# A change to a kernel

A Trainium2 kernel in raw Bass. Each change is traced through the code before it is run; then its result is given, and at the end why.

## The inputs

From the reference program:

~~~python
D_MODEL = 1024
BATCH = 1
SEQ = 1024
DEPTH = 1
DEC_BATCH = 8
DEC_SEQ = 1
PAST_LEN = 1024
PAGE_SIZE = 128
MIX_WIDTH = D_MODEL
HEAD_DIM = 64
CONV_A_WIDTH = MIX_WIDTH // 4
CONV_A_KERNEL = 31
H_DELTA = (3 * MIX_WIDTH) // (8 * HEAD_DIM)
H_FOX = (3 * MIX_WIDTH) // (8 * HEAD_DIM)
DELTA_WIDTH = H_DELTA * HEAD_DIM
FOX_WIDTH = H_FOX * HEAD_DIM
SHORT_CONV = 4
DELTA_CHUNK = 64
Q_BLOCK = 128
FORGET_BIAS_INIT = 2.0
D_FF = ((-(-8 * D_MODEL // 3) + 255) // 256) * 256
SPLITS = [
    CONV_A_WIDTH,
    2 * CONV_A_WIDTH,
    2 * CONV_A_WIDTH + 3 * DELTA_WIDTH,
    2 * CONV_A_WIDTH + 4 * DELTA_WIDTH,
    2 * CONV_A_WIDTH + 4 * DELTA_WIDTH + H_DELTA,
    2 * CONV_A_WIDTH + 4 * DELTA_WIDTH + 2 * H_DELTA,
    2 * CONV_A_WIDTH + 4 * DELTA_WIDTH + 2 * H_DELTA + 3 * FOX_WIDTH,
]
N_IN = SPLITS[-1] + H_FOX
kernel_name = 'hymba_conformer_gdn_fox_step'
~~~

The reference program's inputs, by name, type and shape:

~~~text
x_prompt: float32 [1, 1024, 1024]
x_sample: float32 [8, 1, 1024]
cache_k: float32 [1, 80, 128, 6, 64]
cache_v: float32 [1, 80, 128, 6, 64]
cache_logf: float32 [1, 80, 128, 6]
page_table: int32 [8, 8]
state_conv_a: float32 [1, 8, 30, 256]
state_conv_b: float32 [1, 8, 3, 1152]
state_delta: float32 [1, 8, 6, 64, 64]
w_in: float32 [1, 1024, 3218]
conv_a_w: float32 [1, 31, 256]
conv_a_b: float32 [1, 256]
ln_a_g: float32 [1, 256]
ln_a_b: float32 [1, 256]
conv_b_w: float32 [1, 4, 1152]
a_log: float32 [1, 6]
dt_bias: float32 [1, 6]
norm_b_g: float32 [1, 64]
f_bias: float32 [1, 6]
w_out: float32 [1, 1024, 1024]
g_pre_mix: float32 [1, 1024]
g_post_mix: float32 [1, 1024]
g_pre_ffn: float32 [1, 1024]
g_post_ffn: float32 [1, 1024]
w_gate: float32 [1, 1024, 2816]
w_up: float32 [1, 1024, 2816]
w_down: float32 [1, 2816, 1024]
~~~

## The kernel

This version passes the check below. Parts that the changes do not touch are left out, as marked.

~~~python
from contextlib import ExitStack
import concourse.bass as bass
import numpy as np
from concourse import mybir
F32 = mybir.dt.float32
F32R = mybir.dt.float32r
I32 = mybir.dt.int32
ALU = mybir.AluOpType
ACT = mybir.ActivationFunctionType
AX_X = mybir.AxisListType.X
P = 128
D = 1024
SEQ = 1024
NS = 8
T = SEQ + NS
KD = D // P
# ... lines 17 to 20 left out
HD = 64
H = 6
PAIRS = H // 2
DW = H * HD
# ... lines 25 to 29 left out
NC = SEQ // P
# ... lines 31 to 37 left out
NV = DW + 3 * H
FIRST_TILES = COL_BETA // P
QC_TILES = 2 * DW // P
NPROJ = FIRST_TILES + QC_TILES
T_A, T_GATE, T_QB, T_KB, T_VB, T_Z, T_QC, T_KC = 0, 2, 4, 7, 10, 13, 16, 19
# ... lines 43 to 53 left out
O_PROJ = O_VTOK + 9 * NV * 4 + 24
O_H = O_PROJ + NPROJ * T * 4
O_W = O_H + 2 * KD * T * 4
O_END = 229344
COLS = KD * T * 4
# ... lines 59 to 72 left out
def semaphores(nc, ctx, *names):
    got = [nc.alloc_semaphore(n) for n in names]
    ctx.own.extend(got)
    return got
def constants(nc, m):
    off = O_CONST
# ... lines 79 to 112 left out
    assert off <= O_VTOK, off
def fox_sample_tensors(nc, m):
    at = nc.alloc_sbuf_tensor_at
# ... lines 116 to 121 left out
    off = past + 288
    assert off + 192 + PAIRS * NS * 2 * 4 <= O_END
# ... lines 124 to 129 left out
def first_delta_tensors(nc, m):
    tile = [P, 2 * PAIRS, HD]
    size = 2 * PAIRS * HD * 4
    at = nc.alloc_sbuf_tensor_at
# ... lines 134 to 142 left out
    assert 5 * size <= (T_GATE - T_A) * T * 4
    m.d_far = O_W + 2 * size
    assert 2 * size <= 4096 and 2 * size <= T * 4
def output_weights(nc, m):
    at = nc.alloc_sbuf_tensor_at
    far = O_H + COLS
# ... lines 149 to 152 left out
    assert lo_at[in_first - 1] + 4096 <= O_END and lo_at[KD - 1] + 4096 <= O_H
    assert lo_at[3] + 4096 <= O_FOX
# ... lines 155 to 166 left out
def load_rows(eng, m, c, to, signal):
    for e in range(2):
        src = m.rows_dram[e, :, c].unsqueeze(0).broadcast_to([HD, 2, 2 * PAIRS * HD])
        eng.dma_start(to[e * HD:(e + 1) * HD].rearrange("p k n t -> p k (n t)"), src).then_inc(signal, 16)
# ... lines 171 to 173 left out
class RowNorm:
    def __init__(self, nc, ctx, tag, off):
        at = nc.alloc_sbuf_tensor_at
        self.sums, self.mean, self.root, self.work = [
            at(f"{tag}_{t}", [P, NC + 1], F32, offset=off + n * 64) for n, t in enumerate(("sums", "mean", "root", "work"))]
        self.squared, self.with_eps, self.rooted, self.inverted, self.chain = semaphores(
            nc, ctx, *[f"{tag}_{n}" for n in ("squared", "with_eps", "rooted", "inverted", "chain")])
        self.steps = 0
    def square(self, act, src, junk, c, n):
        act.activation(junk, src, ACT.Square, accum_out=self.sums[0:n, c:c + 1]).then_inc(self.squared, 1)
# ... lines 184 to 228 left out
        at = nc.alloc_sbuf_tensor_at
        self.raw = [at(f"{tag}_raw{s}", [P, KD, P], F32, offset=off + s * 4096) for s in range(2)]
        self.lo = [at(f"{tag}_wlo{s}", [P, KD, P], F32R, offset=off + s * 4096) for s in range(2)]
        self.hi = [at(f"{tag}_whi{s}", [P, KD, P], F32R, offset=off + 8192 + s * 4096) for s in range(2)]
        self.end = off + 16384
def load_norm_rows(nc, m, h_hi, h_lo):
# ... lines 235 to 242 stand in the diff
        w_lo = at("wv_lo", [P, KD, NV], F32R, offset=off + 2 * KD * NV * 4)
        off += 3 * KD * NV * 4
        g_rows = at("ld_g_rows", [P, D], F32, offset=off)
        x = [at(f"ld_x{s}", [P, D], F32, offset=off + 4096 + s * 4096) for s in range(4)]
# ... lines 247 to 250 left out
        assert off + 34048 <= O_H
        ring = WeightRing(nc, ctx, "in", O_W)
        next_in = [nc.alloc_semaphore(f"in_w_in{s}") for s in range(2)]
        ps_t = [ctx.enter_context(nc.psum_tensor(f"ld_ps_t{s}", [P, KD, P], F32)) for s in range(2)]
        ps = ctx.enter_context(nc.psum_tensor("ps_rows", [P, 4, 512], F32))
        (ident_in, g_in, const_in, params_in, gate_cols_in, w_hi_cut, w_lo_cut, scaled, turned, hi_done, lo_done, multiplied, copied,
         cleared, cols_turned, cols_done, warm, next_cut) = semaphores(
             nc, ctx, "ident_in", "ld_g_in", "const_in", "params_in", "wv_gate_cols_in", "wv_hi_cut", "wv_lo_cut", "ld_scaled",
# ... lines 259 to 271 stand in the diff
                load(0)
                sp.dma_start(g_rows[:], m.g_pre_mix[0:1, :].to_broadcast([P, D])).then_inc(g_in, 16)
                sp.dma_start(m.ident[:], m.tables[0]).then_inc(ident_in, 16)
                sp.dma_start(raw[:, :, DW + H:NV], w[:, :, COL_BETA:COL_QC]).then_inc(gate_cols_in, 16)
                for k in range(KD):
# ... lines 277 to 280 left out
                    load(c)
                for s in range(2):
                    sp.dma_start(ring.raw[s][:], w[:, :, s * P:(s + 1) * P]).then_inc(next_in[s], 16)
                sp.wait_ge(const_in, 17 * 16)
            @block.gpsimd
# ... lines 286 to 291 stand in the diff
                    pool.dma_start(rows_a[r:r + KD, :], v.rearrange("l (k p) -> (l k) p", p=P)).then_inc(params_in, 16)
                for v, r in ((m.conv_a_b, CONV_A_B), (m.ln_a_g, LN_G), (m.ln_a_b, LN_B)):
                    pool.dma_start(rows_a[r:r + 2, :], v.rearrange("l (k p) -> (l k) p", p=P)).then_inc(params_in, 16)
                pool.dma_start(rows_a[CONV_A_W:N_COLS_A, :],
                               m.conv_a_w.rearrange("l w (k p) -> (l w k) p", p=P)).then_inc(params_in, 16)
# ... lines 297 to 308 left out
                for n, t in enumerate((m.eye64, m.keep64)):
                    pool.dma_start(t[:], m.tables[9 + n, :, HD:P]).then_inc(const_in, 16)
                pool.wait_ge(cleared, 2)
# ... lines 312 to 314 left out
            def _(act):
                def square(c):
                    n = rows_of(c)
                    act.wait_ge(x_in[c % 4], 16 * (c // 4 + 1))
                    if c >= 3:
                        act.wait_ge(turned, c - 2)
                    norm.square(act, x[c % 4][0:n], xs[c % 3][0:n], c, n)
                    norm.take_root(act, c, c, n)
                def turn(c):
# ... lines 324 to 335 stand in the diff
                    act.wait_ge(w_in[k], 16)
                    act.copy(w_hi[:, k], raw[:, k]).then_inc(w_hi_cut, 1)
                square(0)
                act.wait_ge(gate_cols_in, 16)
                for k in range(4):
# ... lines 341 to 347 left out
                for c in range(1, tiles):
                    if c + 1 < tiles:
                        square(c + 1)
                    turn(c)
                    if c >= 2:
# ... lines 353 to 359 stand in the diff
                def scale(c):
                    n = rows_of(c)
                    norm.take_mean(dve, c, n)
                    norm.invert(dve, c, c, n)
                    dve.wait_ge(norm.inverted, c + 1)
                    if c == 0:
                        dve.wait_ge(g_in, 16)
                    dve.scalar_tensor_tensor(out=xs[c % 3][0:n], in0=x[c % 4][0:n], scalar=norm.factor(c, n),
                                             in1=g_rows[0:n], op0=ALU.mult, op1=ALU.mult).then_inc(scaled, 1)
                def turn(c):
                    n = rows_of(c)
# ... lines 371 to 376 stand in the diff
                def cut_low(k):
                    dve.wait_ge(w_hi_cut, k + 1)
                    dve.tensor_tensor(w_lo[:, k], raw[:, k], w_hi[:, k].bitcast(F32), ALU.subtract).then_inc(w_lo_cut, 1)
                scale(0)
                for k in range(4):
# ... lines 382 to 385 left out
                scale(1)
                for k in (6, 7):
                    cut_low(k)
                for c in range(1, tiles):
# ... lines 390 to 395 stand in the diff
                dve.tensor_copy(m.cols_a[:], ps_t[1][:, 0, 0:N_COLS_A]).then_inc(cols_done, 1)
                dve.tensor_copy(m.cols_b[:], ps_t[1][:, 1, 0:N_COLS_B]).then_inc(cols_done, 1)
            @block.tensor
            def _(pe):
                def turn(c):
                    n = rows_of(c)
                    pe.wait_ge(scaled, c + 1)
                    if c >= 2:
                        pe.wait_ge(lo_done, c - 1)
                    for k in range(KD):
                        last = pe.transpose(ps_t[c % 2][:, k, 0:n], xs[c % 3][0:n, k * P:(k + 1) * P], m.ident[0:n, 0:n])
                    last.then_inc(turned, 1)
                def multiply(c, blocks):
                    n = rows_of(c)
                    pe.wait_ge(lo_done, c + 1)
                    if c >= 4:
                        pe.wait_ge(copied, c - 3)
                    for k in blocks:
                        if c == 0:
                            pe.wait_ge(w_lo_cut, k + 1)
                        hi, lo = h_hi[:, k, tokens(c)], h_lo[:, k, tokens(c)]
                        for i, (a, b) in enumerate(((hi, w_hi), (hi, w_lo), (lo, w_hi))):
                            last = pe.matmul(ps[0:n, c % 4, 0:NV], a, b[:, k], start=(k == 0 and i == 0),
# ... lines 419 to 424 stand in the diff
                turn(1)
                multiply(0, range(4, KD))
                for c in range(1, tiles):
                    if c + 1 < tiles:
                        turn(c + 1)
                    if c == tiles - 1:
                        pe.wait_ge(params_in, 15 * 16)
                        pe.wait_ge(lo_done, tiles - 1)
# ... lines 433 to 439 stand in the diff
        at = nc.alloc_sbuf_tensor_at
        ring, w_in = begun
        ctx.own.extend(w_in)
        w = m.w_in[0].rearrange("(k p) n -> p k n", p=P)
        order = list(range(T_Z)) + [T_QC + j for j in range(PAIRS)] + [T_KC + j for j in range(PAIRS)] + [
            T_Z + j for j in range(PAIRS)]
        N = len(order)
        column = lambda s: order[s] * P if order[s] < FIRST_TILES else COL_QC + (order[s] - FIRST_TILES) * P
# ... lines 448 to 450 left out
        chunk = lambda c: slice(c * P, (c + 1) * P) if c < NC else slice(T - P, T)
        class Place:
            def __init__(self, start, end):
                self.at, self.end = start, end
            def __call__(self, name, shape):
# ... lines 456 to 460 left out
                assert self.at <= self.end, name
# ... lines 462 to 469 left out
        in_k = Place(of_tile(T_KC), O_H)
# ... lines 471 to 487 left out
        assert in_a.at <= of_tile(T_A) + 4 * 2 * NS * (KA - 1) + 4 * NS * NPAGE * H
# ... lines 489 to 502 left out
        main = [ctx.enter_context(nc.psum_tensor(f"pc_main{s}", [P, NG, 512], F32)) for s in range(2)]
        side = [ctx.enter_context(nc.psum_tensor(f"pc_side{s}", [P, 512], F32)) for s in range(2)]
        (w_hi, w_lo, multiplied, act_out, conv_links, b_conv, b_raw, silu_done, squared, u_done, zeroed, a_conv,
         a_samples, b_samples, states_in, sum_rooted, sum_inverted, a_squared, a_eps, a_rooted,
         a_inverted, a_centred, a_scaled, filled, emptied_dve, emptied_act, chain, stored, a_stored, b_stored) = semaphores(
             nc, ctx, *["pc_" + n for n in (
                 "w_hi", "w_lo", "multiplied", "act_out", "conv_links", "b_conv", "b_raw", "silu_done", "squared", "u_done",
# ... lines 510 to 512 left out
        k_stored = semaphores(nc, ctx, *[f"pc_k_stored{b0}" for b0 in range(2)])
        args, exps, ones, logs, gates_done, later_summed, own_done, k_own_stored, gates_stored, inv_hi, head_cut = semaphores(
            nc, ctx, *["gt_" + n for n in ("args", "exps", "ones", "logs", "done", "later_summed", "own_done", "k_own_stored", "stored", "inv_hi", "head_cut")])
        cum_exps, beta_exp_done = semaphores(nc, ctx, "gt_cum_exps", "gt_beta_exp")
        (first_kept, first_argued, first_decayed, first_scaled, first_q_exp, first_qd, first_lower, first_qk, first_chosen,
         first_t_done) = semaphores(nc, ctx, *["d0_" + n for n in (
# ... lines 519 to 521 left out
        group = lambda g: slice(g * TG, (g + 1) * TG)
# ... lines 523 to 526 left out
        raw_gates = m.vtok[:, :, DW:NV]
# ... lines 528 to 555 left out
        number = {what: n for n, what in enumerate(side_work)}
# ... lines 557 to 565 left out
        with nc.Block() as block:
            @block.sync
            def _(sp):
# ... lines 569 to 574 left out
                sp.dma_start(m.o_v_p[0, 0].rearrange("(c p) h d -> p c (h d)", p=P), m.vtok[:, 0:NC, 0:DW]).then_inc(
                    stored, 16)
                sp.dma_start(m.o_v_s[0, :, 0].rearrange("b h d -> b (h d)"), m.vtok[0:NS, NC, 0:DW]).then_inc(
# ... lines 578 to 586 left out
                sp.wait_ge(multiplied, 21)
# ... lines 588 to 638 left out
            def _(pe):
                def fill(n):
# ... lines 641 to 644 left out
                    if kind == "own_v":
                        for j in range(PAIRS):
                            last = pe.transpose(bank[:, j * NS:(j + 1) * NS], m.vtok[0:NS, NC, j * P:(j + 1) * P],
# ... lines 648 to 723 left out
                    elif kind == "cums":
                        wait_emptied(pe, number["gates",])
                        for n0, table in enumerate((m.block_cumul, m.block_later, m.head_ones)):
# ... lines 727 to 735 left out
                    elif kind == "c_rows":
                        wait_emptied(pe, number["c_sum",])
                        wait_emptied(pe, number["cums",])
                        for n0, t in enumerate((neg_c[:].rearrange("p h t -> p (h t)"), m.cums[:].rearrange("p c n -> p (c n)"),
                                                m.gb[:, 1].rearrange("p c b i -> p (c b i)"))):
                            last = pe.transpose(bank[0:H * NC, n0 * P:(n0 + 1) * P], t, m.ident[:])
                    elif kind == "gram":
                        b, = what
                        wait_emptied(pe, number["spread", 2 * PAIRS - 1, NG - 1])
                        for i in range(PAIRS):
                            for e in range(2):
                                rows, cols = slice(e * HD, (e + 1) * HD), slice(b * HD, (b + 1) * HD)
# ... lines 748 to 765 left out
                for s in range(N):
                    if s > 0:
                        pe.wait_ge(w_lo, s)
                    if s >= 2:
                        wait_taken(pe, s - 2)
                    for k in range(KD):
                        for n, (a, c) in enumerate(((ring.hi, h_hi), (ring.hi, h_lo), (ring.lo, h_hi))):
# ... lines 773 to 775 left out
                        if k == KD - 1:
                            last.then_inc(multiplied, 1)
# ... lines 778 to 780 left out
            def _(act):
                def cut(s):
                    act.wait_ge(w_in[s % 2], 16 * (s // 2 + 1))
                    if s >= 2:
                        act.wait_ge(multiplied, s - 1)
                    act.copy(ring.hi[s % 2][:], ring.raw[s % 2][:]).then_inc(w_hi, 1)
                def take(s):
                    act.wait_ge(multiplied, s + 1)
                    t = order[s]
# ... lines 790 to 839 left out
                for s in range(1, N):
                    if s + 1 < N:
                        act.wait_ge(multiplied, s)
# ... lines 843 to 922 left out
            def _(dve):
# ... lines 924 to 928 left out
                def cut(s):
                    dve.wait_ge(w_hi, s)
                    dve.tensor_tensor(ring.lo[s % 2][:], ring.raw[s % 2][:], ring.hi[s % 2][:].bitcast(F32),
                                      ALU.subtract).then_inc(w_lo, 1)
# ... lines 933 to 950 left out
                def conv(s):
                    j = s - CONV[0]
                    ps, tile = main[s % 2], m.proj[:, T_QB + j]
# ... lines 954 to 958 left out
                    dve.wait_ge(multiplied, s + 1)
                    dve.tensor_copy(raw_b[:, j], ps[:, 2, SEQ - KB + 1 - 2 * TG:TG]).then_inc(b_raw, 1)
                    link(dve.tensor_scalar(out, ps[:, :, 0:TG], w_b(j, 3), None, ALU.mult))
                    for n, tap in enumerate((2, 1, 0)):
                        back = n + 1
                        dve.scalar_tensor_tensor(out=out[:, 1:NG, 0:back], in0=ps[:, 0:NG - 1, TG - back:TG],
                                                 scalar=w_b(j, tap), in1=out[:, 1:NG, 0:back], op0=ALU.mult, op1=ALU.add)
                        link(dve.scalar_tensor_tensor(out=out[:, :, back:TG], in0=ps[:, :, 0:TG - back],
                                                      scalar=w_b(j, tap), in1=out[:, :, back:TG], op0=ALU.mult,
                                                      op1=ALU.add))
                    last = dve.scalar_tensor_tensor(out=tile[:, SEQ:T], in0=ps[:, 2, SEQ - 2 * TG:TG], scalar=w_b(j, 3),
# ... lines 970 to 979 left out
                def lower_inverse(g):
                    bank, n = empty("inv", g), 512 if g < 2 else NS
                    dve.wait_ge(inv_hi, g + 1)
                    cols = slice(g * 512, g * 512 + n)
# ... lines 984 to 1020 left out
                for s in range(1, N):
# ... lines 1022 to 1047 left out
                    if s == 20:
                        for g in range(NG):
                            bank, n = empty("a_spread", g), 512 if g < 2 else NS
                            cols = slice(g * 512, g * 512 + n)
# ... lines 1052 to 1093 left out
                    elif s in (16, 17):
                        tap_some(4)
                        assert s == 16 or done[0] == 2 * KA, done
# ... lines 1097 to 1122 left out
                    if s == 21:
                        dve.wait_ge(first_scaled, 1)
                        dve.wait_ge(multiplied, s)
# ... lines 1126 to 1137 left out
def delta_rule(nc, m):
    with Phase(nc) as ctx:
        at = nc.alloc_sbuf_tensor_at
        W = 2 * PAIRS * HD
        spaces = [[O_H + KD * T * 4, O_W], [m.d_far, O_TAIL_KV], [m.d_near, O_PROJ + T_QB * T * 4]]
# ... lines 1143 to 1168 left out
        ps = ctx.enter_context(nc.psum_tensor("dl_ps", [P, 8, 512], F32))
        heads = lambda b: ps[:, b, 0:W].rearrange("p (n t) -> p n t", n=2 * PAIRS)
        stage = (4, 5)
        update, out = 6, 7
        half = lambda e: slice(e * HD, (e + 1) * HD)
# ... lines 1174 to 1180 left out
        (state_zero, keep_ready, qd_ready, diff_added, gram_done, rows_done, uw_done, ws_done, s_done,
         o_done, q_spread, q_exp_done, decay_done, u_copied, w_copied, o_copied, q_copied,
         beta_decayed, lt_done, qk_done, ke_done, kd_done, vb_done, v_new_done, s_added, keys_used,
         first_masked, tt_init, q_zeroed, q_high, q_low) = semaphores(nc, ctx, *["dl_" + n for n in names])
        slot_names = ("x_done", "tt_done", "x_copied", "t_added", "t_turned")
        x_done, tt_done, x_copied, t_added, t_turned = [
            semaphores(nc, ctx, *[f"dl_{n}{s}" for s in range(2)]) for n in slot_names]
        keys_in = semaphores(nc, ctx, *[f"dl_keys_in{p}" for p in range(3)])
        scored = semaphores(nc, ctx, *[f"dl_scored{p}" for p in range(3)])
        tokens = lambda c, n: slice(c * P + n // PAIRS * HD, c * P + n // PAIRS * HD + HD)
# ... lines 1191 to 1195 left out
        with nc.Block() as block:
# ... lines 1197 to 1218 left out
            def _(act):
# ... lines 1220 to 1223 left out
                def copy_query(c):
# ... lines 1225 to 1227 left out
                    act.copy(q_rows[:], ps[:, 2 * (c % 2) + 1, 0:DW]).then_inc(q_copied, 1)
# ... lines 1229 to 1246 left out
                def copy_out(c):
                    act.wait_ge(o_done, 2 * c + 2)
                    act.copy(m.yT[:, 2:2 + PAIRS, c * P:(c + 1) * P].rearrange("p i (b t) -> p i b t", b=2),
                             ps[:, out, 0:W].rearrange("p (b i t) -> p i b t", b=2, i=PAIRS)).then_inc(o_copied, 1)
# ... lines 1251 to 1340 left out
            def _(dve):
# ... lines 1342 to 1370 left out
                def new_values(c, b):
# ... lines 1372 to 1376 left out
                    part = ps[:, update, 0:PAIRS * HD].rearrange("p (i d) -> p i d", i=PAIRS)
                    dve.tensor_tensor(v_new[:], u[:, b * PAIRS:(b + 1) * PAIRS], part, ALU.add).then_inc(v_new_done, 1)
                def new_state(c, b):
# ... lines 1380 to 1383 left out
                    for i in range(PAIRS):
                        k = b * PAIRS + i
                        last = dve.scalar_tensor_tensor(out=m.state[:, i], in0=m.state[:, i],
                                                        scalar=m.exps[:, 2, c, k:k + 1],
                                                        in1=ps[:, update, i * HD:(i + 1) * HD], op0=ALU.mult, op1=ALU.add)
                    last.then_inc(s_added, 1)
                grams = ps[:, stage[0]:stage[1] + 1, 0:W].rearrange("p b (i k t) -> p b i k t", i=PAIRS, k=2)
# ... lines 1391 to 1463 left out
            def _(pe):
# ... lines 1465 to 1488 left out
                def spread_query(c):
                    pe.wait_ge(q_low, 1)
                    j, e = divmod(c, 2)
                    pe.matmul(ps[:, 2 * (c % 2) + 1, 0:DW], m.head_hl[:, j, e * HD:e * HD + 1].to_broadcast([P, P]),
                              q_hl[:], start=True, stop=True).then_inc(q_spread, 1)
                def gram(c):
# ... lines 1495 to 1500 left out
                    for n, e in pair_up:
                        i = n % PAIRS
                        into = ps[half(e), stage[n // PAIRS], i * P:(i + 1) * P].rearrange("p (k t) -> p k t", k=2)
                        last = pe.matmul(into, m.proj[half(e), T_KB + i, tokens(c, n)],
                                         m.proj[half(e), T_QB + i:T_KB + i + 1:T_KB - T_QB, tokens(c, n)], start=True,
                                         stop=True)
                    last.then_inc(gram_done, 1)
                def turn_rows(c):
# ... lines 1509 to 1513 left out
                    for bank, t in zip(stage, (T_KB, T_VB)):
                        for n, e in pair_up:
                            last = pe.matmul(heads(bank)[half(e), n], m.proj[half(e), t + n % PAIRS, tokens(c, n)],
# ... lines 1517 to 1529 left out
                def from_state(c, b):
# ... lines 1531 to 1535 left out
                    for i in range(PAIRS):
                        for e in range(2):
                            last = pe.matmul(ps[half(e), update, i * HD:(i + 1) * HD], neg_w[half(e), b * PAIRS + i],
# ... lines 1539 to 1548 left out
                def from_values(c, b):
                    pe.wait_ge(v_new_done, 2 * c + b + 1)
                    for i in range(PAIRS):
                        for e in range(2):
                            last = pe.matmul(ps[half(e), update, i * HD:(i + 1) * HD], kd[c % 2][half(e), b * PAIRS + i],
# ... lines 1554 to 1600 left out
def attend(nc, m):
    with Phase(nc) as ctx:
        at = nc.alloc_sbuf_tensor_at
        off = O_H + KD * T * 4
# ... lines 1605 to 1625 left out
        assert off <= O_H + KD * T * 4 + KD * D * 4 + 4096, off
# ... lines 1627 to 1629 left out
        off = shared
# ... lines 1631 to 1637 left out
        assert off <= O_TAIL_KV, off
        off = O_TAIL_KV + 2 * SEQ * 4
# ... lines 1640 to 1643 left out
        assert off <= O_FOX - 2560, off
        off = O_FOX - 2560
        hl = [put(f"hl{s}", [P, 512], F32R) for s in range(2)]
        sq_last = put("sq_last", [P, PAIRS, P])
        assert off <= O_FOX + 2 * NS * NPAGE * H * 4, off
        assert 2 * ROOM * DW * 4 == 3 * KV_BYTES
# ... lines 1650 to 1653 left out
        assert 3 * KV_BYTES + 4 * NC * P * 4 <= T_Z * T * 4
        ps = ctx.enter_context(nc.psum_tensor("at_ps", [P, 8, 512], F32))
        scores_of = lambda e: ps[:, 2 * e:2 * e + 2].rearrange("p b n -> p (b n)")
        bank_of = lambda n: ps[:, (4, 5, 7)[n % 3]]
        out = ps[:, 6, 0:P]
        half = lambda e: slice(e * HD, (e + 1) * HD)
        flat = lambda t: t.rearrange("p b g h -> p (b g h)")
        last_chunk = slice(T - P, T)
        wide = lambda g: slice(g * 512, (g + 1) * 512)
        (s_done, masked, maxed, exp_done, filled, emptied_dve, emptied_act, pv_done, y_done, p_padded, sample_mixed,
         qkv_copied, inv_done) = semaphores(
# ... lines 1665 to 1667 left out
        (states_in, ab_ready, keys_ready, logf_added, peaked, diag_done, shifted, p_done, den_summed, dx_used, decayed,
         stored, squared, small_ready, rooted, inverted, hl_zeroed, hi_done, chain, topped, den_chain, gated) = semaphores(
             nc, ctx, *["as_" + n for n in (
                 "states_in", "ab_ready", "keys_ready", "logf_added", "peaked", "diag_done", "shifted", "p_done",
                 "den_summed", "dx_used", "decayed", "stored", "squared", "small_ready", "rooted", "inverted", "hl_zeroed",
                 "hi_done", "chain", "topped", "den_chain", "gated")])
        values_in = semaphores(nc, ctx, *[f"as_values_in{s}" for s in range(2)])
        bias_in = [m.first_bias_in] + semaphores(nc, ctx, "at_bias_in1", "at_bias_in2")
# ... lines 1676 to 1712 left out
        for u, (j, i) in enumerate(units):
# ... lines 1714 to 1730 left out
        place = {w: n for n, w in enumerate(items)}
# ... lines 1732 to 1738 left out
        with nc.Block() as block:
            @block.sync
            def _(sp):
                def load_values(n):
                    s, r = PIECES[n]
                    for k, g in enumerate(PARTS[r]):
# ... lines 1745 to 1822 left out
            def _(pe):
# ... lines 1824 to 1835 left out
                def fill(n):
# ... lines 1837 to 1901 left out
                    elif kind == "inv":
                        g = what[1]
                        pe.wait_ge(inverted, 1)
                        for k, c in enumerate(range(4 * g, min(4 * g + 4, NC + 1))):
# ... lines 1906 to 1924 left out
                    elif kind == "values":
# ... lines 1926 to 1931 left out
                        for k, g in enumerate(PARTS[r]):
# ... lines 1933 to 1942 left out
                def values(u):
# ... lines 1944 to 1948 left out
                    for b in range(i + 1):
                        for e in range(2):
                            last = pe.matmul(out[half(e)], m.vtok[:, b, j * P + e * HD:j * P + (e + 1) * HD],
# ... lines 1952 to 1976 left out
            def _(act):
# ... lines 1978 to 1982 left out
                def empty(n):
# ... lines 1984 to 1995 left out
                    elif kind == "o":
                        cols = slice(SEQ + NS // 2 * what[1], SEQ + NS // 2 * (what[1] + 1))
# ... lines 1998 to 2010 left out
                def cut_high(what):
# ... lines 2012 to 2015 left out
                    if what == ("inv", 2):
                        act.copy(hl_of(what)[0:count, 0:NS], bank_of(n)[0:count, P - NS:P]).then_inc(hi_done, 1)
                    else:
                        act.copy(hl_of(what)[0:count], bank_of(n)[0:count]).then_inc(hi_done, 1)
# ... lines 2020 to 2059 left out
            def _(dve):
# ... lines 2061 to 2087 left out
                def empty(n):
# ... lines 2089 to 2129 left out
                    elif kind in HL:
                        dve.wait_ge(hi_done, hl_blocks.index(what) + 1)
# ... lines 2132 to 2194 left out
def mix_and_feed(nc, m):
    with Phase(nc) as ctx:
        at = nc.alloc_sbuf_tensor_at
        tiles = NC + 1
        chunk_at = (NC,) + tuple(range(NC))
        rows_of = lambda c: P if c < NC else NS
        tokens = lambda c: slice(c * P, c * P + rows_of(c))
        rows_at = lambda p: rows_of(chunk_at[p])
        tokens_at = lambda p: tokens(chunk_at[p])
        group = lambda g: slice(g * TG, (g + 1) * TG)
# ... lines 2205 to 2207 left out
        KH = KD // 2
        BLOCK = KH * TH * 4
        STAT = KH * P * 4
        near, next_to, mid, far = O_PROJ, O_PROJ + COLS, O_PROJ + 2 * COLS, O_H + COLS
# ... lines 2212 to 2219 left out
        y_lo = at("mo_y_lo", [P, KD, T], F32R, offset=O_H)
        h2 = at("h2", [P, KD, T], F32, offset=O_H)
        h2_lo = at("h2_lo", [P, KD, T], F32R, offset=O_H)
        o_hi, o_raw, o_lo, o_in, o_hi_cut, o_lo_cut = m.o_hi, m.o_raw, m.o_lo, m.o_in, m.o_hi_cut, m.o_lo_cut
        low, high = slice(0, KH), slice(KH, KD)
        first, second = slice(0, TH), slice(TH, T)
        own_hi = at("h2_own_hi", [P, KD, TH], F32R, offset=next_to)
        own_lo = at("h2_own_lo", [P, KD, TH], F32R, offset=next_to + 2 * BLOCK)
        t1_hi, t3_hi, t4_hi, b22_hi, t2_hi, t2_lo = [
            at(f"h2_{n}", [P, KH, TH], F32R, offset=far + k * BLOCK)
            for k, n in enumerate(("t1_hi", "t3_hi", "t4_hi", "b22_hi", "t2_hi", "t2_lo"))]
# ... lines 2231 to 2234 left out
        raw = [at(f"ff_raw{s}", [P, 2, KD, P], F32, offset=o) for s, o in enumerate((O_CONST + 512, near + 8 * STAT))]
        w_hi = [at(f"ff_w_hi{s}", [P, KH, P], F32R, offset=near + 2 * s * STAT) for s in range(4)]
        w_lo = [at(f"ff_w_lo{s}", [P, KH, P], F32R, offset=near + (2 * s + 1) * STAT) for s in range(4)]
        off = near + 8 * STAT + 8192
# ... lines 2239 to 2242 left out
        assert off + 4 * 2080 <= next_to
# ... lines 2244 to 2248 left out
        assert far + 6 * BLOCK + 8256 <= O_END and mid + 16384 + 8256 <= O_H and 512 + 8192 <= 9472
# ... lines 2250 to 2258 left out
        assert kept + 16512 <= far + 6 * BLOCK
# ... lines 2260 to 2264 left out
        blocks = [[at(f"ff_a{n}_{k}", [P, KH * P], F32, offset=o) for k, o in enumerate(offsets)]
                  for n, offsets in ((11, a11_at), (12, a12_at), (21, a21_at), (22, a22_at))]
        a11, a12, a21, a22 = blocks
        last_hi = [at(f"ff_last_hi{k}", [P, KH * P], F32R, offset=o) for k, o in enumerate(a11_at)]
        last_lo = [at(f"ff_last_lo{k}", [P, KH * P], F32R, offset=o) for k, o in enumerate(a22_at)]
        p_at = [m_at[2], m_at[3], m_at[0], m_at[1], s_at[2], s_at[3], s_at[0], s_at[1]]
        p_hi = [at(f"ff_p_hi{s}", [P, 260], F32R, offset=o) for s, o in enumerate(p_at)]
        p_raw = [at(f"ff_p_raw{s}", [P, 260], F32, offset=o + 2048) for s, o in enumerate(p_at)]
        p_lo = [at(f"ff_p_lo{s}", [P, 260], F32R, offset=o + 2048) for s, o in enumerate(p_at)]
        acc = at("ff_acc", [P, KD, T], F32, offset=O_H)
# ... lines 2275 to 2278 left out
        junk = [at(f"ff_junk{s}", [P, D], F32, offset=o) for s, o in enumerate((a21_at[8], O_VTOK))]
        ff_g = at("ff_g", [P, D], F32, offset=O_VTOK + 4096)
        ps = ctx.enter_context(nc.psum_tensor("mf_ps", [P, 8, 512], F32))
        bank = lambda b: ps[:, b]
        rows_banks = lambda p: slice(2, 4) if p % 2 == 0 else slice(0, 2)
        turn_banks = lambda p: slice(6, 8) if p % 2 == 0 and p < tiles - 1 else slice(4, 6)
        wide = lambda b, n: ps[0:n, b].rearrange("p b n -> p (b n)")
        halves = lambda t: t.rearrange("p (a n) -> p a n", a=2)
        columns = lambda b: ps[:, b].rearrange("p b (k t) -> p (b k) t", k=4)
        end_banks = lambda t: slice(4 + 2 * (t % 2), 6 + 2 * (t % 2))
        tasks = [(0, 1), (1, 1), (0, 2), (1, 2), (0, 6), (0, 7), (0, 5), (1, 7), (0, 4), (0, 3), (1, 6), (1, 5), (1, 4),
                 (1, 3)] + [(u, n) for u in range(2, NF) for n in (1, 6, 2, 7, 5, 4, 3)]
        place = {task: q for q, task in enumerate(tasks)}
# ... lines 2292 to 2295 left out
        banks_of = lambda u, n: slice(first_bank(u, n), first_bank(u, n) + 2)
        in_ps = lambda u, n: ps[:, banks_of(u, n), 0:TQ]
# ... lines 2298 to 2313 left out
        columns_of = lambda j: (slice(256, TH), slice(0, 256))[pass_of(j)]
# ... lines 2315 to 2322 left out
        in_banks = lambda n: ps[:, 2 * n:2 * n + 2, 0:TQ]
# ... lines 2324 to 2328 left out
        known = [slice(0, 252), slice(252, 380)]
        tail = slice(380, TH)
        early = slice(0, 380)
        other = lambda j: slice(TH + j.start, TH + j.stop)
        (mix_g_in, ff_g_in, y_hi_cut, y_lo_cut, mixed, scaled, x1_done, h_done, turned, h2_done,
         own_hi_cut, own_lo_cut, t13_done, tail_done, t2_done, t4_done, moving_hi, moving_lo, b22_lo_cut) = semaphores(
# ... lines 2335 to 2338 left out
        x_in = semaphores(nc, ctx, *[f"mo_x_in{s}" for s in range(2)])
        x1_stored = semaphores(nc, ctx, *[f"mo_x1_stored{s}" for s in range(2)])
        early_summed = nc.alloc_semaphore("ff_early_summed")
        (sum_ready, w_hi_cut, w_lo_cut, multiplied, s1_done, u2_done, u3_done, c11_gated, c11_hidden, c22_done, c21_done,
         c12_done, gated, hidden, step_hi, step_lo, down_done, added, end_turned, end_scaled, sums_set, summed_pool,
         summed_dve, stored, t_summed, t_stored, s3_done, s2_done, s1_sum_done, s4_done, last_hi_cut, last_lo_cut, copied,
         u3_summed, c22_summed) = semaphores(
             nc, ctx, *["ff_" + n for n in (
                 "sum_ready", "w_hi_cut", "w_lo_cut", "multiplied", "s1_done", "u2_done", "u3_done", "c11_gated",
                 "c11_hidden", "c22_done", "c21_done", "c12_done", "gated", "hidden", "step_hi", "step_lo", "down_done",
                 "added", "end_turned", "end_scaled", "sums_set", "summed_pool", "summed_dve", "stored", "t_summed",
                 "t_stored", "s3_done", "s2_done", "s1_sum_done", "s4_done", "last_hi_cut", "last_lo_cut", "copied",
                 "u3_summed", "c22_summed")])
        w_in = semaphores(nc, ctx, "ff_w_in0", "ff_w_in1")
        hid_stored = semaphores(nc, ctx, "ff_hid_stored0", "ff_hid_stored1")
        step_in = semaphores(nc, ctx, *[f"ff_step_in{s}" for s in range(4)])
        block_in = semaphores(nc, ctx, *[f"ff_block_in{s}" for s in range(8)])
        pass_in = semaphores(nc, ctx, *[f"ff_pass_in{s}" for s in range(8)])
        x1_in = semaphores(nc, ctx, *[f"ff_x1_in{c}" for c in range(tiles)])
# ... lines 2358 to 2376 left out
        with nc.Block() as block:
            @block.sync
            def _(sp):
                def load_x(p):
                    c = chunk_at[p]
                    src = m.x_prompt[0, c * P:(c + 1) * P] if c < NC else m.x_sample[:, 0]
                    sp.dma_start(x[p % 2][0:rows_of(c)], src).then_inc(x_in[p % 2], 16)
# ... lines 2384 to 2389 left out
                def store_hidden(i):
                    sp.wait_ge(c11_hidden, i + 1)
                    sp.wait_ge(hidden, 3 * (i + 1))
                    for n, (f, a) in enumerate(((0, 0), (1, 0), (1, 1))):
# ... lines 2394 to 2448 left out
                sp.wait_ge(multiplied, place[NF - 1, 2] + 1)
                for j in range(2, 2 + LEAD):
                    load_block(j)
                for j in range(2, STEPS):
# ... lines 2453 to 2461 left out
                    elif 46 <= j < 46 + tiles:
                        c = end_order[j - 46]
                        sp.dma_start(x1[c][0:rows_of(c)], m.x1_dram[tokens(c)]).then_inc(x1_in[c], 16)
                for t, c in enumerate(end_order):
                    out = m.o_y_p[0, c * P:(c + 1) * P] if c < NC else m.o_y_s[:, 0]
                    if t == LAST_TWO[1]:
                        for part in range(2):
                            cols = slice(part * 512, (part + 1) * 512)
# ... lines 2470 to 2476 left out
                    sp.dma_start(out, x1[c][0:rows_of(c)]).then_inc(stored, 16)
# ... lines 2478 to 2480 left out
            def _(pool):
# ... lines 2482 to 2528 left out
                for u in range(NF):
# ... lines 2530 to 2532 left out
                    if u % 2 == 1:
                        i = u // 2
                        for n, (done, f, a) in enumerate(((c22_done, 1, 1), (c21_done, 1, 0), (c12_done, 0, 1))):
# ... lines 2536 to 2547 left out
            def _(act):
# ... lines 2549 to 2558 left out
                def cut_w(q):
# ... lines 2560 to 2565 left out
                    if q >= 4:
                        act.wait_ge(multiplied, q - 3)
                    act.copy(w_hi[q % 4][:], stationary(u, n)).then_inc(w_hi_cut, 1)
                def keep_first(u):
                    act.wait_ge(multiplied, place[u, 1] + 1)
# ... lines 2571 to 2573 left out
                def gate_first(u):
                    i = u // 2
                    act.wait_ge(multiplied, place[u, 2] + 1)
# ... lines 2577 to 2585 left out
                def moving_part(to, src):
                    act.copy(to, src).then_inc(moving_hi, 1)
# ... lines 2588 to 2602 left out
                def copy_first(n):
                    act.wait_ge(added, n + 1)
                    act.copy(c12(n), c11(n)).then_inc(copied, 1)
                def fifth_out(j, n):
                    act.wait_ge(down_done, 4 * j + n + 1)
                    act.copy(in_two(c22(n)), in_banks(n)).then_inc(copied, 1)
# ... lines 2609 to 2706 left out
            def _(dve):
# ... lines 2708 to 2727 left out
                def moving_part(count, to, src, hi):
                    dve.wait_ge(moving_hi, count)
                    dve.tensor_tensor(to, src, hi.bitcast(F32), ALU.subtract).then_inc(moving_lo, 1)
                def fourth(j):
                    dve.tensor_tensor(h2[:, high, j], h2[:, high, j], t2[:, :, j], ALU.subtract).then_inc(t4_done, 1)
                def second_sum(u):
                    dve.wait_ge(multiplied, place[u, 6] + 1)
# ... lines 2735 to 2738 left out
                def third_sum(u):
                    dve.wait_ge(multiplied, place[u, 7] + 1)
# ... lines 2741 to 2744 left out
                def hide_first(u):
                    i = u // 2
                    dve.wait_ge(multiplied, place[u, 2] + 1)
# ... lines 2748 to 2750 left out
                def last_sum(u, n):
                    i = u // 2
                    dve.wait_ge(multiplied, place[u, n] + 1)
# ... lines 2754 to 2810 left out
                def subtract_out(j, n):
# ... lines 2812 to 2814 left out
                    dve.tensor_tensor(part, part, ps[:, n, 0:width_of(j)], ALU.subtract).then_inc(added, 1)
                def product_out(j, n):
# ... lines 2817 to 2819 left out
                    elif product == SECOND:
                        dve.wait_ge(copied, n + 1)
# ... lines 2822 to 2824 left out
                    elif product == FIFTH:
                        dve.wait_ge(copied, KH + n + 1)
# ... lines 2827 to 2974 left out
            def _(pe):
# ... lines 2976 to 3041 left out
                def product(q):
# ... lines 3043 to 3047 left out
                    if u == 0 and n in (6, 7, 5, 4):
# ... lines 3049 to 3055 left out
                        last.then_inc(multiplied, 1)
# ... lines 3057 to 3063 left out
                    last.then_inc(multiplied, 1)
                def wait_out(j, n):
# ... lines 3066 to 3068 left out
                    elif j < WIDE:
                        if before == THIRD:
                            pe.wait_ge(copied, KH + n + 1)
# ... lines 3072 to 3142 left out
def program(nc, m):
    at = nc.alloc_sbuf_tensor_at
# ... lines 3145 to 3148 left out
    m.rows_dram = nc.dram_tensor("delta_rows", [2, 2, NC, 2 * PAIRS * HD], F32).ap()
# ... lines 3150 to 3155 left out
    m.vtok = at("vtok", [P, NC + 1, NV], F32, offset=O_VTOK)
# ... lines 3157 to 3159 left out
    h_hi = at("h_hi", [P, KD, T], F32R, offset=O_H)
    h_lo = at("h_lo", [P, KD, T], F32R, offset=O_H + COLS)
# ... lines 3162 to 3230 left out
~~~

## The check

Each version is built for the chip and then run in the instruction-level simulator with its race detector on. The run must end, and the outputs must be finite and agree with the reference within bounds. A version can fail by a data race, a semaphore race, a deadlock, NaN or inf, wrong values, a read of memory that it has not written, or a refusal by the build. The simulator fills memory that was never written with NaN and refuses most reads of bytes that still belong to an earlier tile. The race detector takes semaphore waits and drains, with what follows from them, as order. Queue order serves between TensorE's matmuls and transposes, except in the row-tile case below; on another engine it does not order a compute instruction's write after an earlier compute instruction's read, whatever the distance. It also counts as data races, when nothing orders them, two engines on one PSUM bank and 32-partition quadrant, reads included; two matmuls from different row tiles of one tiling mode into one bank and quadrant; and two Pool instructions in which different Q7 cores both read or both write the same 16 partitions, the cores being counted from each operand's start partition. A wait on an engine's compute instruction covers its earlier compute instructions. Most reads of SBUF or PSUM bytes last written under another tensor's name are refused, padding included.

## Change 1, to the kernel above

~~~diff
--- before.py
+++ after.py
@@ -235,8 +235,10 @@
     with Phase(nc) as ctx:
         at = nc.alloc_sbuf_tensor_at
         tiles = NC + 1
-        rows_of = lambda c: P if c < NC else NS
-        tokens = lambda c: slice(c * P, c * P + rows_of(c))
+        order = [*range(NC - 1), NC, NC - 1]
+        LAST = tiles - 2
+        rows_of = lambda c: P if order[c] < NC else NS
+        tokens = lambda c: slice(order[c] * P, order[c] * P + rows_of(c))
         off = O_PROJ
         raw = at("wv_raw", [P, KD, NV], F32, offset=off)
         w_hi = at("wv_hi", [P, KD, NV], F32R, offset=off + KD * NV * 4)
@@ -259,13 +261,16 @@
              "ld_turned", "ld_hi_done", "ld_lo_done", "rows_multiplied", "rows_copied", "rows_cleared", "cols_turned",
              "cols_done", "ld_warm", "ld_next_cut")
         x_in = semaphores(nc, ctx, *[f"x_in{n}" for n in range(4)])
+        summed, hi_packed, lo_packed = semaphores(nc, ctx, "ld_summed", "ld_hi_packed", "ld_lo_packed")
+        pack = at("ld_pack", [P, KD, 32 + NS], F32R, offset=off + 34048)
+        assert off + 34048 + KD * (32 + NS) * 4 <= O_H
         w_in = semaphores(nc, ctx, *[f"wv_in{k}" for k in range(KD)])
         w = m.w_in[0].rearrange("(k p) n -> p k n", p=P)
         with nc.Block() as block:
             @block.sync
             def _(sp):
                 def load(c):
-                    src = m.x_prompt[0, c * P:(c + 1) * P] if c < NC else m.x_sample[:, 0]
+                    src = m.x_prompt[0, tokens(c)] if order[c] < NC else m.x_sample[:, 0]
                     if c >= 4:
                         sp.wait_ge(scaled, c - 3)
                     sp.dma_start(x[c % 4][0:rows_of(c)], src).then_inc(x_in[c % 4], 16)
@@ -286,6 +291,7 @@
             def _(pool):
                 pool.memset(m.vtok[:, NC], 0.0).then_inc(cleared, 1)
                 pool.memset(m.head_wide[:], 0.0).then_inc(cleared, 1)
+                pool.memset(pack[:].bitcast(F32), 0.0).then_inc(cleared, 1)
                 pool.wait_ge(scaled, 3)
                 for v, r in ((m.g_pre_mix, G_PRE_MIX), (m.g_post_mix, G_POST_MIX), (m.g_pre_ffn, G_PRE_FFN),
                              (m.g_post_ffn, G_POST_FFN)):
@@ -324,12 +330,13 @@
                     n = rows_of(c)
                     act.wait_ge(turned, c + 1)
                     act.copy(h_hi[:, :, tokens(c)], ps_t[c % 2][:, :, 0:n]).then_inc(hi_done, 1)
+                    if c == LAST:
+                        act.wait_ge(cleared, 3)
+                        act.copy(pack[:, :, 0:NS], ps_t[c % 2][:, :, 0:n]).then_inc(hi_packed, 1)
                 def copy_rows(c):
                     n = rows_of(c)
                     act.wait_ge(multiplied, c + 1)
-                    if c == NC:
-                        act.wait_ge(cleared, 1)
-                    act.copy(m.vtok[0:n, c], ps[0:n, c % 4, 0:NV]).then_inc(copied, 1)
+                    act.copy(m.vtok[0:n, order[c]], ps[0:n, c % 4, 0:NV]).then_inc(copied, 1)
                 act.wait_ge(cols_done, 1)
                 act.activation(norm.work[:, 0:1], m.eps[:, 0:1], ACT.Sqrt).then_inc(warm, 1)
                 def cut_high(k):
@@ -353,7 +360,6 @@
                         copy_rows(c - 2)
                 act.wait_ge(next_in[0], 16)
                 act.copy(ring.hi[0][:], ring.raw[0][:]).then_inc(next_cut, 1)
-                copy_rows(tiles - 2)
                 copy_rows(tiles - 1)
             @block.vector
             def _(dve):
@@ -371,6 +377,10 @@
                     dve.wait_ge(hi_done, c + 1)
                     dve.tensor_tensor(h_lo[:, :, tokens(c)], ps_t[c % 2][:, :, 0:n], h_hi[:, :, tokens(c)].bitcast(F32),
                                       ALU.subtract).then_inc(lo_done, 1)
+                    if c == LAST:
+                        dve.wait_ge(hi_packed, 1)
+                        dve.tensor_tensor(pack[:, :, 32:32 + NS], ps_t[c % 2][:, :, 0:n], pack[:, :, 0:NS].bitcast(F32),
+                                          ALU.subtract).then_inc(lo_packed, 1)
                 for n, v in enumerate((RMS_EPS, LN_EPS, 1.0)):
                     dve.memset(m.eps[:, n:n + 1], v).then_inc(cols_done, 1)
                 dve.wait_ge(warm, 1)
@@ -390,6 +400,12 @@
                     if c + 1 < tiles:
                         scale(c + 1)
                     turn(c)
+                dve.wait_ge(multiplied, LAST + 1)
+                dve.wait_ge(cleared, 1)
+                dve.tensor_copy(m.vtok[0:NS, NC], ps[0:NS, LAST % 4, 0:NV]).then_inc(summed, 1)
+                dve.wait_ge(summed, 1)
+                dve.tensor_tensor(m.vtok[0:NS, NC], ps[32:32 + NS, LAST % 4, 0:NV], m.vtok[0:NS, NC], ALU.add).then_inc(
+                    summed, 1)
                 dve.wait_ge(next_cut, 1)
                 dve.tensor_tensor(ring.lo[0][:], ring.raw[0][:], ring.hi[0][:].bitcast(F32), ALU.subtract)
                 dve.wait_ge(cols_turned, 1)
@@ -419,6 +435,16 @@
                                              stop=(k == KD - 1 and i == 2))
                         if k == KD - 1:
                             last.then_inc(multiplied, 1)
+                def multiply_samples(c):
+                    pe.wait_ge(cleared, 3)
+                    pe.wait_ge(hi_packed, 1)
+                    pe.wait_ge(lo_packed, 1)
+                    pe.wait_ge(copied, c - 3)
+                    for k in range(KD):
+                        for i, b in enumerate((w_hi, w_lo)):
+                            last = pe.matmul(ps[0:32 + NS, c % 4, 0:NV], pack[:, k], b[:, k], start=(k == 0 and i == 0),
+                                             stop=(k == KD - 1 and i == 1))
+                    last.then_inc(multiplied, 1)
                 pe.wait_ge(ident_in, 16)
                 turn(0)
                 multiply(0, range(4))
@@ -433,7 +459,10 @@
                         pe.transpose(ps_t[1][:, 0, 0:N_COLS_A], rows_a[:], m.ident[0:N_COLS_A, 0:N_COLS_A])
                         pe.transpose(ps_t[1][:, 1, 0:N_COLS_B], rows_b[:], m.ident[0:N_COLS_B, 0:N_COLS_B]).then_inc(
                             cols_turned, 1)
-                    multiply(c, range(KD))
+                    if c == LAST:
+                        multiply_samples(c)
+                    else:
+                        multiply(c, range(KD))
     return ring, next_in
 def project_and_convolve(nc, m, h_hi, h_lo, begun):
     with Phase(nc) as ctx:
~~~

### Trace

1. Diff in order.
   - Hunk 1: new `order = [0..6, 8, 7]`, `LAST = 7`; `rows_of` and `tokens` go through `order`.
   - Hunk 2: semaphores `summed`, `hi_packed`, `lo_packed`; SBUF `pack` [128, 8, 40] F32R at `off + 34048`; `load` takes its source by `order[c]`.
   - Hunk 3: Pool zeroes `pack`, third increment of `cleared`.
   - Hunk 4: the ScalarE `turn(7)` copies `ps_t[1]` a second time, into `pack[:, :, 0:8]`; `copy_rows` writes `vtok[..., order[c]]` and loses its `cleared` wait.
   - Hunk 5: `copy_rows(tiles - 2)` goes.
   - Hunk 6: the VectorE `turn(7)` writes `pack[:, :, 32:40]` from `ps_t[1]`.
   - Hunk 7: VectorE builds `vtok[0:8, 8]` from partitions 0:8 and 32:40 of `ps` bank 3.
   - Hunks 8 and 9: PE `multiply_samples(7)` replaces `multiply(7, ...)`.

2. Order and indices. For c = 0, `order[0]` = 0, tokens 0:128. For c = 4 tokens are 512:640. For c = 7, `order[7]` = 8 gives 8 rows, tokens 1024:1032. For c = 8, `order[8]` = 7 gives 128 rows, tokens 896:1024. Together they cover 0:1032 once. `load(7)` reads `x_sample[:, 0]` into `x[3][0:8]`, and `load(8)` reads `x_prompt[0, 896:1024]` into `x[0]` after `scaled` >= 5, when `x[0]` of c = 4 has been scaled. The norm column is indexed by c with n rows, consistently in `square` and `scale`. Indices hold.

3. Space. KD * NV * 4 = 8 * 402 * 4 = 12864, three of them 38592. Adding 34048 and 1280 for `pack` gives 73920 from `O_PROJ`. `COL_BETA` is 512 + 4 * 384 = 2048 by the splits, so `FIRST_TILES` = 16, `NPROJ` = 22 and the projection area is 22 * 4128 = 90816 bytes. `O_H` lies at its end, so there are 16896 bytes to spare. The existing assert ends the earlier tensors at `off + 34048`, where `pack` begins.

4. `cleared`. Three Pool increments in order: vtok, head_wide, pack. `pool.wait_ge(cleared, 2)` follows all three instructions; since a wait on a compute instruction covers its engine's earlier compute instructions, value 2 still stands for head_wide. PE, which reads `pack`, and ScalarE, which writes it, wait for 3. VectorE waits for 1 before `vtok[0:8, 8]`, which covers the vtok memset. The other `copy_rows` calls touch only slots 0 to 7, never the zeroed slot, so the removed wait is not missed.

5. Who writes `pack`? Pool zeroes all 40 columns per k; ScalarE overwrites 0:8 after `cleared` 3, VectorE overwrites 32:40 after `hi_packed` 1, which follows `cleared` 3. Columns 8:32 keep zeros, so the stationary operand is fully written under its own name. The memset goes through an F32 view of an F32R tensor; the printed lines show no rule against it, and zero needs no rounding. VectorE's write is to different columns than its in1, `pack[:, :, 0:8]`, which `hi_packed` covers.

6. `copied` and the `ps` banks. ScalarE copies rows 0 to 6 in the loop (c = 8 does rows 6), making `copied` 7, then `copy_rows(8)` makes 8. `multiply_samples(7)` waits `copied` >= 4: bank 3 held c = 3, the fourth copy. `multiply(8)` waits `copied` >= 5 for bank 0, last copied as c = 4. No printed PE wait exceeds 5. `multiplied` rises once per tile, with 8 on the last sample matmul; `copy_rows(8)` waits 9. No stall.

7. Sample product. Output `ps[0:40, 3, 0:402]` fits one bank (1608 bytes). Rows 0:8 become hi·w_hi + hi·w_lo, and rows 32:40 lo·w_hi + lo·w_lo. Their sum is the three former products plus a tiny fourth. `start` is on the first matmul only, and it covers quadrants 0 and 1, as the Trainium skill's PSUM page describes for the zero region. Values are right.

8. The VectorE sum. The first copy waits `multiplied` 8 and writes `vtok[0:8, 8]`; `summed` 1 is awaited; then in0 is PSUM at partition 32, in1 SBUF at partition 0. Only one input is PSUM, and only one is SBUF, so the two-SBUF quadrant rule does not apply. PE is then on bank 0 and ScalarE's `copy_rows(8)` reads bank 0; bank 3 has no other user. Clean.

9. Does the params transpose overwrite `ps_t[1]` while the pack reads are still pending? At c = 8 PE waits `lo_done` >= 8, which does not cover the pack reads. But PE ran `multiply_samples(7)` in the iteration before, with `pe.wait_ge(hi_packed, 1)` and `pe.wait_ge(lo_packed, 1)`. Both reads are over. PE's earlier `turn(8)` uses `ps_t[0]`. This closes.

10. What orders the four reads of `ps_t[1]` at c = 7 among ScalarE and VectorE? ScalarE: `act.wait_ge(turned, 8)`; `act.copy(h_hi..., ps_t[1])` with `hi_done` to 8; `act.wait_ge(cleared, 3)`; `act.copy(pack[:, :, 0:NS], ps_t[1][:, :, 0:8])` with `hi_packed` to 1. VectorE: `dve.wait_ge(hi_done, 8)`; `tensor_tensor(h_lo..., ps_t[1], ...)` with `lo_done` to 8; `dve.wait_ge(hi_packed, 1)`; the pack subtraction.
    The first ScalarE read precedes VectorE's first read through `hi_done` 8. The second ScalarE read precedes VectorE's second read through `hi_packed` 1. Between ScalarE's second read and VectorE's first read there is nothing: VectorE starts its h_lo read once `hi_done` is 8, the moment at which ScalarE is also free to start the pack copy. ScalarE waits there only for `cleared`, a Pool semaphore met long before. It never waits for `lo_done`.

11. Do the two touch the same bank and quadrant? `ps_t[1]` is [128, 8, 128] F32, 4096 bytes per partition, thus two banks. Both instructions read `[:, :, 0:8]`, all 128 partitions and all k, so both banks and all four quadrants are shared. Both being reads does not help: the PSUM page of the Trainium skill says that ScalarE-read with VectorE-read on one bank and quadrant raises `PSUM_COLLISION`, and the check counts reads too. For c = 0 to 6 and for c = 8, ScalarE does only one read, the one that `hi_done` signals, so the pair exists at c = 7 alone.

12. Weighing. Indices, space, `cleared`, `copied`, the zero padding and the sum of two halves hold. The unordered pair in step 10 exists on every schedule, since no chain of waits joins the two instructions. The F32 memset of an F32R tensor is a smaller build doubt. The forecast is a PSUM bank conflict between ScalarE's pack copy and VectorE's `h_lo` subtraction on `ps_t[1]`, reported as a data race.

Verdict before the run: it fails with a data race (chance of passing: 4 in 100).

### Result

The version failed with a data race.

~~~text
PsumBankConflict: PSUM bank conflict (core 0): DVE READ(ld_ps_t1) and the earlier Activation READ(ld_ps_t1) both use PSUM bank 2, partitions 0-31, and nothing orders them: the earlier instruction is Activation instruction #41 and engine DVE is only synchronized with Activation instructions through #40.
Prior Instruction I-296 : ACT TensorCopy wait:S[rows_cleared]>=3 out=[dt.float32r@ld_pack_135_set:[[320, 128], [40, 8], [1, 8]]] in=[dt.float32@ld_ps_t1_set:[[1024, 128], [128, 8], [1, 8]]]  update:S[ld_hi_packed]++1
Current Instruction I-453 : DVE TensorTensor wait:S[ld_hi_done]>=8 out=[dt.float32r@h_lo_111_set+1024:[[8256, 128], [1032, 8], [1, 8]]] in=[dt.float32@ld_ps_t1_set:[[1024, 128], [128, 8], [1, 8]], dt.float32@h_hi_110_set+1024:[[8256, 128], [1032, 8], [1, 8]]] op=AluOpType.subtract  update:S[ld_lo_done]++1
~~~

## Trying a fix

Step 10 of the trace found this: I-296, ScalarE #41, is the copy into `pack`, and I-453's wait for `ld_hi_done` 8 covers ScalarE only through #40. VectorE's `h_lo` read at c = 7 must also wait for `hi_packed`.

~~~diff
--- before.py
+++ after.py
@@ -376,8 +376,9 @@
                     n = rows_of(c)
                     dve.wait_ge(hi_done, c + 1)
+                    if c == LAST:
+                        dve.wait_ge(hi_packed, 1)
                     dve.tensor_tensor(h_lo[:, :, tokens(c)], ps_t[c % 2][:, :, 0:n], h_hi[:, :, tokens(c)].bitcast(F32),
                                       ALU.subtract).then_inc(lo_done, 1)
                     if c == LAST:
-                        dve.wait_ge(hi_packed, 1)
                         dve.tensor_tensor(pack[:, :, 32:32 + NS], ps_t[c % 2][:, :, 0:n], pack[:, :, 0:NS].bitcast(F32),
                                           ALU.subtract).then_inc(lo_packed, 1)
~~~

Both ScalarE reads of `ps_t[1]` at c = 7 now end before either VectorE read starts, and the `pack` subtraction stays behind the same wait. No count changes. No cycle arises: ScalarE reaches `hi_packed` after `turned` 8 and `cleared` 3, neither of which needs VectorE's `turn(7)`. What remains is a fault hidden behind the first, in the packed product, the sum over partitions 0:8 and 32:40, or a left-out line. That risk looks small. Chance of passing: 88 in 100.

The patched version passed the check.

The pass confirms that `dve.wait_ge(hi_packed, 1)` ahead of the `h_lo` subtraction orders the reads, and that the rest of change 1 passes with it; the patched version was not run on a chip. The patch cures the fault. It gives up starting the c = 7 `h_lo` subtraction before the `pack` copy ends. A `lo_done` >= 8 wait before ScalarE's `pack` copy could serve instead, but was not run.

## Why change 1 failed

The deciding rule, that two engines on one PSUM bank and quadrant conflict even when both read, comes from the check's text and from the Trainium skill's PSUM page. In the passing kernel ScalarE's `turn` reads `ps_t` once per tile, and `hi_done` signals exactly that read.

The PSUM page measured ScalarE-read with VectorE-read collisions on trn2 as raising the error and mostly returning wrong data. `hi_done` releases VectorE at about the time at which ScalarE goes on to its pack copy, so harm on a chip is likely when they overlap (not run).

The trace in hindsight. Steps 10 and 11 decided it, and both hold. The recounts hold: 73920 against 90816 leaves 16896 bytes, and `copied` ends at 8. Step 3's end of the earlier tensors leans partly on left-out lines. The doubt in step 12 about the F32 memset of an F32R tensor is settled for the build and the check, since the patched version keeps that memset and passed.

To carry over. When a change adds an access to PSUM on one engine after the instruction whose semaphore releases another engine onto the same bank and quadrant, check what orders the added access with the other engine's, even if both only read.
